# A change to a kernel

A Trainium2 kernel in Tile for eight cores. Each change is traced through the code before it is run; then its result is given, and at the end why.

## The reference

~~~python
import jax, jax.numpy as jnp
from jax import lax
import numpy as np
D_MODEL = 2048
BATCH = 1
SEQ = 1024
DEPTH = 1
PLE_DIM = 256
D_MIX = D_MODEL
D_GLA = D_MIX // 2
D_SB = D_MIX - D_GLA
GLA_HEADS = 4
GLA_DK = (D_GLA // 2) // GLA_HEADS
GLA_DV = D_GLA // GLA_HEADS
GLA_GATE_RANK = 16
GLA_TAU = 16.0
GLA_CHUNK = 64
SB_HEADS = 8
SB_DH = D_SB // SB_HEADS
SB_BLOCK = 128
EPS = 1e-6
GLA_QK = GLA_HEADS * GLA_DK
SPLITS = [GLA_QK, GLA_QK, D_GLA, D_GLA, GLA_GATE_RANK, D_SB, D_SB, D_SB, D_SB]
D_IN = sum(SPLITS)
kernel_name = "hybrid_gla_stickbreaking_parallel_heads"
def rmsnorm(x, g):
    xf = x.astype(jnp.float32)
    return xf * lax.rsqrt(jnp.mean(xf * xf, axis=-1, keepdims=True) + EPS) * g.astype(jnp.float32)
def gla_chunked(q, k, v, log_a):
    B, S, H, dk = q.shape
    dv = v.shape[-1]
    C = GLA_CHUNK
    n = S // C
    def to_chunks(t):
        return t.astype(jnp.float32).reshape(B, n, C, H, t.shape[-1]).transpose(1, 0, 3, 2, 4)
    qc = to_chunks(q) * (dk ** -0.5)
    kc = to_chunks(k)
    vc = to_chunks(v)
    bc = jnp.cumsum(to_chunks(log_a), axis=3)
    causal = jnp.tril(jnp.ones((C, C), dtype=bool))[None, None, :, :, None]
    def step(state, inp):
        qi, ki, vi, bi = inp
        inter = jnp.einsum('bhcd,bhde->bhce', qi * jnp.exp(bi), state)
        diff = bi[:, :, :, None, :] - bi[:, :, None, :, :]
        decay = jnp.exp(jnp.where(causal, diff, -jnp.inf))
        scores = jnp.einsum('bhid,bhjd,bhijd->bhij', qi, ki, decay)
        intra = jnp.einsum('bhij,bhje->bhie', scores, vi)
        b_last = bi[:, :, -1:, :]
        new_state = state * jnp.exp(b_last)[:, :, 0, :, None] + jnp.einsum(
            'bhcd,bhce->bhde', ki * jnp.exp(b_last - bi), vi)
        return new_state, inter + intra
    s0 = jnp.zeros((B, H, dk, dv), jnp.float32)
    _, out = lax.scan(step, s0, (qc, kc, vc, bc))
    return out.transpose(1, 0, 3, 2, 4).reshape(B, S, H, dv)
def stick_breaking(q, k, v):
    S = q.shape[2]
    scale = q.shape[-1] ** -0.5
    qf, kf, vf = (t.astype(jnp.float32) for t in (q, k, v))
    outs = []
    for blk in range(S // SB_BLOCK):
        t0 = blk * SB_BLOCK
        t1 = t0 + SB_BLOCK
        z = jnp.einsum('bhtd,bhsd->bhts', qf[:, :, t0:t1], kf[:, :, :t1]) * scale
        t_idx = jnp.arange(t0, t1)[:, None]
        s_idx = jnp.arange(t1)[None, :]
        before = s_idx < t_idx
        log_keep = jnp.where(before, jax.nn.log_sigmoid(-z), 0.0)
        suffix = lax.cumsum(log_keep, axis=3, reverse=True) - log_keep
        w = jnp.where(before, jnp.exp(jax.nn.log_sigmoid(z) + suffix), 0.0)
        outs.append(jnp.einsum('bhts,bhsd->bhtd', w, vf[:, :, :t1]))
    return jnp.concatenate(outs, axis=2)
def setup_float32(seed: int = 0) -> dict:
    key = jax.random.key(0)
    ks = jax.random.split(key, 12)
    f32 = jnp.float32
    x = jax.random.normal(ks[0], (BATCH, SEQ, D_MODEL), f32)
    p = jax.random.normal(ks[1], (DEPTH, BATCH, SEQ, PLE_DIM), f32)
    g_pre = 1.0 + 0.02 * jax.random.normal(ks[2], (DEPTH, D_MODEL), f32)
    w_in = jax.random.normal(ks[3], (DEPTH, D_MODEL, D_IN), f32) * D_MODEL ** -0.5
    w_a2 = jax.random.normal(ks[4], (DEPTH, GLA_GATE_RANK, GLA_QK), f32) * GLA_GATE_RANK ** -0.5
    b_a = 0.1 * jax.random.normal(ks[5], (DEPTH, GLA_QK), f32)
    g_gla_head = 1.0 + 0.02 * jax.random.normal(ks[6], (DEPTH, GLA_DV), f32)
    w_out = jax.random.normal(ks[7], (DEPTH, D_MIX, D_MODEL), f32) * D_MIX ** -0.5
    g_post = 1.0 + 0.02 * jax.random.normal(ks[8], (DEPTH, D_MODEL), f32)
    w_ple_gate = jax.random.normal(ks[9], (DEPTH, D_MODEL, D_MODEL), f32) * D_MODEL ** -0.5
    b_ple_gate = 0.02 * jax.random.normal(ks[10], (DEPTH, D_MODEL), f32)
    w_ple_proj = jax.random.normal(ks[11], (DEPTH, PLE_DIM, D_MODEL), f32) * PLE_DIM ** -0.5
    return {"x": x, "p": p, "g_pre": g_pre, "w_in": w_in, "w_a2": w_a2, "b_a": b_a,
            "g_gla_head": g_gla_head, "w_out": w_out, "g_post": g_post,
            "w_ple_gate": w_ple_gate, "b_ple_gate": b_ple_gate, "w_ple_proj": w_ple_proj}
def reference_float32(x, p, g_pre, w_in, w_a2, b_a, g_gla_head, w_out, g_post,
              w_ple_gate, b_ple_gate, w_ple_proj):
    B, S, _ = x.shape
    out_dtype = x.dtype
    h_res = x.astype(jnp.float32)
    offsets = np.cumsum(SPLITS)[:-1].tolist()
    for i in range(DEPTH):
        h = rmsnorm(h_res, g_pre[i])
        u = h @ w_in[i].astype(jnp.float32)
        (gq, gk, gv, g_gate, g_lr, sq, sk, sv, s_gate) = jnp.split(u, offsets, axis=-1)
        log_a = jax.nn.log_sigmoid(g_lr @ w_a2[i].astype(jnp.float32) + b_a[i]) / GLA_TAU
        o_gla = gla_chunked(gq.reshape(B, S, GLA_HEADS, GLA_DK),
                            gk.reshape(B, S, GLA_HEADS, GLA_DK),
                            gv.reshape(B, S, GLA_HEADS, GLA_DV),
                            log_a.reshape(B, S, GLA_HEADS, GLA_DK))
        o_gla = rmsnorm(o_gla, g_gla_head[i]).reshape(B, S, D_GLA) * jax.nn.silu(g_gate)
        def heads(t):
            return t.reshape(B, S, SB_HEADS, SB_DH).transpose(0, 2, 1, 3)
        o_sb = stick_breaking(heads(sq), heads(sk), heads(sv))
        o_sb = o_sb.transpose(0, 2, 1, 3).reshape(B, S, D_SB) * jax.nn.silu(s_gate)
        mix = jnp.concatenate([o_gla, o_sb], axis=-1) @ w_out[i].astype(jnp.float32)
        h_res = h_res + rmsnorm(mix, g_post[i])
        gate = jax.nn.sigmoid(h_res @ w_ple_gate[i].astype(jnp.float32) + b_ple_gate[i])
        h_res = h_res + gate * (p[i].astype(jnp.float32) @ w_ple_proj[i].astype(jnp.float32))
    return h_res.astype(out_dtype)
_drawn_inputs = setup_float32
def setup_float32(seed=0):
    import zlib
    import numpy as np
    out = dict(_drawn_inputs(seed))
    spreads = {}
    factors = {}
    for name, (base, spread) in spreads.items():
        noise = np.random.default_rng([zlib.crc32(name.encode()), seed]).standard_normal(out[name].shape)
        drawn = base * np.exp(spread * noise) if base else spread * noise
        out[name] = __import__('jax').numpy.asarray(drawn.astype(out[name].dtype))
    for name, factor in factors.items():
        out[name] = (out[name] * factor).astype(out[name].dtype)
    return out
def setup_inputs():
    return {k: jnp.asarray(v).astype(jnp.bfloat16) for k, v in setup_float32(0).items()}
def reference(**inputs):
    out = reference_float32(**{k: v.astype(jnp.float32) for k, v in inputs.items()})
    return jax.tree.map(lambda v: v.astype(jnp.bfloat16), out)
~~~

## The kernel

This version passes the check below. Parts that the changes do not touch are left out, as marked.

~~~python
import concourse.bass as bass
from concourse import mybir
from concourse.kernels.custom_comms.mesh import (
    tile_mesh_alltoall_device,
)
from concourse.libnrt import CoreAddress, get_dma_mask_from_physical, logical_to_physical_core_id
from contextlib import ExitStack
F32 = mybir.dt.float32
BF = mybir.dt.bfloat16
ACT = mybir.ActivationFunctionType
OP = mybir.AluOpType
GROUPS = [list(range(8))]
P = 128
EPS = 1e-6
KB = 1024
CL = 1e17
def input_shard_spec():
    return {
# ... lines 19 to 21 left out
        "g_gla_head": (None, "hbm"),
    }
def kernel(tc, ins, outs):
    with ExitStack() as es:
        build(tc, ins, outs, es)
def route(arm, dst):
    base = arm.logical - arm.logical % 8
    phys = logical_to_physical_core_id(base + dst, arm.node_id_4)
    to = CoreAddress.from_physical(phys)
    return to.pnc, to.rid, get_dma_mask_from_physical(arm.pa.phys % 128, phys % 128)
def route_in(arm, src, dst):
    base = arm.logical - arm.logical % 8
    a = logical_to_physical_core_id(base + src, arm.node_id_4)
    b = logical_to_physical_core_id(base + dst, arm.node_id_4)
    return get_dma_mask_from_physical(a % 128, b % 128)
class Filler:
    def __init__(self):
        self.q = []
    def add(self, g):
        self.q.append(g)
    def run(self, n):
        while n > 0 and self.q:
            try:
                next(self.q[0])
                n -= 1
            except StopIteration:
                self.q.pop(0)
    def drain(self):
        self.run(10 ** 9)
    def drain_first(self, k):
        left = len(self.q) - k
        while len(self.q) > max(left, 0):
            try:
                next(self.q[0])
            except StopIteration:
                self.q.pop(0)
def build(tc, ins, outs, es):
    nc = tc.nc
    x, p_in, w_in = ins["x"], ins["p"], ins["w_in"]
    out = outs[0]
    pid = nc.sync.partition_id()
    head = pid // 2
    const = es.enter_context(tc.tile_pool(name="const", bufs=1))
    big = es.enter_context(tc.tile_pool(name="big", bufs=1))
    att = es.enter_context(tc.tile_pool(name="att", bufs=1))
    work = es.enter_context(tc.tile_pool(name="work", bufs=2))
    mmp = es.enter_context(tc.tile_pool(name="mm", bufs=4, space=bass.MemoryType.PSUM))
    zzp = es.enter_context(tc.tile_pool(name="zz", bufs=2, space=bass.MemoryType.PSUM))
    trp = es.enter_context(tc.tile_pool(name="tr", bufs=1, space=bass.MemoryType.PSUM))
    pop = es.enter_context(tc.tile_pool(name="po", bufs=1, space=bass.MemoryType.PSUM))
# ... lines 72 to 124 stand in the diff
    zreg = nc.gpsimd.to_reg(0.0)
    nc.gpsimd.affine_select(ident[:], ones_pp[:], [[-1, P]], OP.is_equal, zreg, base=0, channel_multiplier=1)
    mhalf = const.tile([P, 4], F32, name="mhalf")
    nc.gpsimd.memset(mhalf[:], -0.5)
    identf = const.tile([P, P], F32, name="identf")
    nc.gpsimd.tensor_copy(identf[:], ident[:])
    onesf = const.tile([P, P], F32, name="onesf")
    nc.gpsimd.memset(onesf[:], 1.0)
    pen0 = work.tile([P, P], BF, name="pen0", bufs=1)
    nc.gpsimd.memset(pen0[:], -1e30)
    pen = const.tile([P, P], BF, name="pen")
    nc.gpsimd.affine_select(pen[:], pen0[:], [[1, P]], OP.is_ge, zreg, base=0, channel_multiplier=-1)
    keep = const.tile([P, P], BF, name="keep")
    nc.gpsimd.affine_select(keep[:], ones_pp[:], [[1, P]], OP.is_ge, zreg, base=0, channel_multiplier=-1)
    zeros = const.tile([P, 1], BF, name="zeros")
    nc.gpsimd.memset(zeros[:], 0.0)
    cmask = const.tile([P, 4, P], BF, name="cmask")
    nc.gpsimd.memset(cmask[:], 1.0)
    nc.gpsimd.memset(cmask[:, :, 0:1], 0.0)
    S = att.tile([P, 8, P], BF, name="S")
    nc.gpsimd.memset(S[:], 0.0)
    vsb = att.tile([P, 8, P], BF, name="vsb")
    vg = att.tile([P, 8, P], BF, name="vg")
# ... lines 148 to 157 stand in the diff
        nc.vector.tensor_scalar(r[:], ssq, 1.0 / n, EPS, OP.mult, OP.add)
        nc.gpsimd.tensor_tensor(dst, r[:], mhalf[:, 0:width], OP.pow)
    es.enter_context(tc.manual_schedule(engines={mybir.EngineType.PE, mybir.EngineType.SP}))
    gT = trp.tile([P, 16], BF, name="gTp", tag="tr")
# ... lines 162 to 207 stand in the diff
        yield
    def allof(g):
        for _ in g:
            pass
# ... lines 212 to 233 stand in the diff
    B = att.tile([P, 8, P], F32, name="B")
    dec = att.tile([P, 8, 1], F32, name="dec")
    ei = att.tile([P, 8, P], BF, name="ei")
    e0 = att.tile([P, 8, P], BF, name="e0")
    eq = att.tile([P, 8, P], BF, name="eq")
    ek = [att.tile([P, 8, (s + 1) * 32], BF, name=f"ek{s}") for s in range(4)]
    def decay(n):
        tl = trp.tile([16, 512], BF, name="tl", tag="tr")
        sl = slice(n * 512, (n + 1) * 512)
        for i in range(4):
            nc.tensor.transpose(tl[:, i * P:(i + 1) * P], lr[:, n * 4 + i, :], ident[:])
        nc.vector.tensor_copy(lrT[:, sl], tl[:])
    def decay_b(n):
        sl = slice(n * 512, (n + 1) * 512)
        cs = slice(n * 4, (n + 1) * 4)
        pa = mm(512, "pa")
        nc.tensor.matmul(pa[:], wa2[:], lrT[:, sl], start=True, stop=True)
        a1 = big.tile([P, 512], F32, name="a1", tag="g2", bufs=4, offset=121 * KB)
        a2 = big.tile([P, 512], F32, name="a2", tag="g2", bufs=4, offset=121 * KB)
        nc.scalar.activation(a2[:], pa[:], ACT.Abs, bias=ba32[:, 0:1])
        nc.vector.tensor_scalar(a1[:], pa[:], ba32[:, 0:1], 0.0, OP.add, OP.min)
        nc.scalar.activation(a2[:], a2[:], ACT.Exp, scale=-1.0)
        nc.scalar.activation(a2[:], a2[:], ACT.Ln, bias=1.0)
        nc.vector.tensor_tensor(a1[:], a1[:], a2[:], OP.subtract)
        Bn = B[:, cs, :]
        nc.vector.tensor_tensor_scan(Bn.rearrange("p c t -> p (c t)"), cmask[:].rearrange("p c t -> p (c t)"), a1[:], 0.0, OP.mult, OP.add)
        nc.scalar.activation(dec[:, cs, :], Bn[:, :, P - 1:P], ACT.Exp, scale=IT)
        nc.scalar.activation(ei[:, cs, :], Bn, ACT.Exp, scale=IT)
        d0 = big.tile([P, 4, P], F32, name="d0", tag="g2", bufs=4, offset=121 * KB)
        nc.vector.tensor_tensor(d0[:], Bn[:, :, P - 1:P].broadcast_to([P, 4, P]), Bn, OP.subtract)
        nc.scalar.activation(e0[:, cs, :], d0[:], ACT.Exp, scale=IT)
        dq = big.tile([P, 4, P], F32, name="dq", tag="g2", bufs=4, offset=121 * KB)
        for s in range(4):
            ref = Bn[:, :, s * 32 + 15:s * 32 + 16].broadcast_to([P, 4, 32])
            nc.vector.tensor_tensor(dq[:, :, s * 32:(s + 1) * 32], Bn[:, :, s * 32:(s + 1) * 32], ref, OP.subtract)
        nc.scalar.activation(eq[:, cs, :], dq[:], ACT.Exp, scale=IT)
        nc.vector.tensor_scalar(eq[:, cs, :], eq[:, cs, :], CL, None, OP.min)
        for s in range(4):
            wdt = (s + 1) * 32
            ref = Bn[:, :, s * 32 + 15:s * 32 + 16].broadcast_to([P, 4, wdt])
            dk = big.tile([P, 4, wdt], F32, name="dk", tag="g2", bufs=4, offset=121 * KB)
            nc.vector.tensor_tensor(dk[:], ref, Bn[:, :, 0:wdt], OP.subtract)
            e = ek[s][:, cs, :]
# ... lines 277 to 332 stand in the diff
        tp = trp.tile([P, 2, P], BF, name="tpp", tag="tr")
        for k in range(2):
            nc.tensor.transpose(tp[:, k, :], pin[:, k * P:(k + 1) * P], ident[:])
        pT = const.tile([P, 2, P], BF, name="pT")
        nc.vector.tensor_copy(pT[:], tp[:])
        yield
        for n in range(4):
            ps = mm(512, "pw_ps")
            for k in range(2):
                nc.tensor.matmul(ps[:], pT[:, k, :], wple[:, k, n * 512:(n + 1) * 512], start=(k == 0), stop=(k == 1))
            nc.scalar.copy(pw[:, n * 512:(n + 1) * 512], ps[:])
            yield
    osb = big.tile([P, 8, P], BF, name="osb", offset=135 * KB)
    ws, kaps = {}, {}
    def sb_z(i):
        n = (i + 1) * P
        lq = qT[:, i * P:(i + 1) * P]
        kap = big.tile([P, 1024], F32, name="kap", tag="f4", bufs=2, offset=109 * KB)
        beta = big.tile([P, 1024], BF, name="beta", tag="b2", bufs=2, offset=117 * KB)
        for b in range(0, n, 512):
            e = min(n, b + 512)
            z = zzp.tile([P, 512], F32, name="z", tag="zz")
            last = e == n
# ... lines 356 to 363 stand in the diff
        w = big.tile([P, 1024], BF, name="w", tag="w", offset=128 * KB)
        nc.vector.tensor_tensor(w[:, 0:n], beta[:, 0:n], R[:, 2:n + 2], OP.mult)
        ws[i] = w
    wTs = {}
    def sb_t(i):
        w = ws.pop(i)
        tp = trp.tile([P, 8, P], BF, name="tpw", tag="tr")
        for j in range(i + 1):
            nc.tensor.transpose(tp[:, j, :], w[:, j * P:(j + 1) * P], ident[:])
        wT = big.tile([P, 8, P], BF, name="wT", tag="c2", bufs=2, offset=121 * KB)
        nc.scalar.copy(wT[:, 0:i + 1, :], tp[:, 0:i + 1, :])
        wTs[i] = wT
    def sb_pv(i):
        wT = wTs.pop(i)
        po = pop.tile([P, P], F32, name="po", tag="po")
# ... lines 379 to 386 stand in the diff
        nc.vector.tensor_tensor(e0[:], k3, e0[:], OP.mult)
        tp = trp.tile([P, 8, P], BF, name="tpk", tag="tr")
        for c in range(8):
            nc.tensor.transpose(tp[:, c, :], e0[:, c, :], ident[:])
        nc.scalar.copy(ksT[:], tp[:])
        nc.vector.tensor_tensor(eq[:], q3, eq[:], OP.mult)
        for s in range(4):
            wdt = (s + 1) * 32
            nc.vector.tensor_tensor(ek[s][:], k3[:, :, 0:wdt], ek[s][:], OP.mult)
        yield
        stp = None
        for c in range(7):
            if c % 4 == 0:
                pk = mm(512, "pk")
                for d in range(c, min(c + 4, 7)):
                    nc.tensor.matmul(pk[:, (d % 4) * P:(d % 4 + 1) * P], ksT[:, d, :], vg[:, d, :], start=True, stop=True)
            pkc = pk[:, (c % 4) * P:(c % 4 + 1) * P]
            stc = work.tile([P, P], F32, name="stc")
            if c == 0:
                nc.vector.tensor_copy(stc[:], pkc)
            else:
                nc.vector.scalar_tensor_tensor(stc[:], stp[:], dec[:, c, 0:1], pkc, OP.mult, OP.add)
            nc.gpsimd.tensor_copy(stb[:, c, :], stc[:])
            stp = stc
            if c == 3:
                yield
        nc.vector.tensor_tensor(ei[:], q3, ei[:], OP.mult)
        yield
        for hh in range(2):
            S_ps = mm(512, "S_ps")[:].rearrange("p (c j) -> p c j", c=4)
            cs = slice(hh * 4, hh * 4 + 4)
            for s in range(4):
                wdt = (s + 1) * 32
                for c in range(4):
                    cc = hh * 4 + c
                    nc.tensor.matmul(S_ps[0:wdt, c, s * 32:wdt], ek[s][:, cc, :], eq[:, cc, s * 32:wdt], start=True, stop=True)
            for s in range(4):
                wdt = (s + 1) * 32
                if s:
                    nc.scalar.copy(S[0:s * 32, cs, s * 32:wdt], S_ps[0:s * 32, :, s * 32:wdt])
                nc.vector.tensor_tensor(S[s * 32:wdt, cs, s * 32:wdt], S_ps[s * 32:wdt, :, s * 32:wdt],
                                        keep[s * 32:wdt, s * 32:wdt].unsqueeze(1).broadcast_to([32, 4, 32]), OP.mult)
            yield
        yield from gla_out()
    og = big.tile([P, 8, 130], BF, name="og", offset=130 * KB)
    def gla_out():
        for hh in range(2):
            po = mm(512, "pog")[:].rearrange("p (c j) -> p c j", c=4)
            for c4 in range(4):
                c = hh * 4 + c4
                nc.tensor.matmul(po[:, c4, :], S[:, c, :], vg[:, c, :], start=True, stop=(c == 0))
                if c:
                    nc.tensor.matmul(po[:, c4, :], ei[:, c, :], stb[:, c - 1, :], start=False, stop=True)
            for c4 in range(4):
# ... lines 441 to 450 stand in the diff
    wog = [None] * 8
    gof = [44, 48, 52, 56, 73, 65, 69, 32]
    def load_wog(*ks):
        for k in ks:
            wog[k] = big.tile([P, 2048], BF, name=f"wog{k}", offset=gof[k] * KB)
            nc.sync.dma_start(out=wog[k][:], in_=wov[:, k, :])
    wgv = ins["w_ple_gate"][0].rearrange("(k p) c -> p k c", p=P)
    wgs = [None] * 16
# ... lines 459 to 474 stand in the diff
        F.run(fill[st][0])
        if 1 <= st < 9:
            sb_t(order[st - 1])
# ... lines 478 to 504 stand in the diff
    gTt = att.tile([P, 8, P], BF, name="gTt")
    mix = [mm(512, f"mix{n}") for n in range(4)]
    for k in range(8):
        for n in range(4):
            nc.tensor.matmul(mix[n][:], rsb[:, k, :], wos[k][:, n * 512:(n + 1) * 512], start=(k == 0), stop=False)
    bple = big.tile([1, 2048], BF, name="bple", offset=77 * KB)
    nc.sync.dma_start(out=bple[:], in_=ins["b_ple_gate"][0:1, :])
    sq = work.tile([P, 4], F32, name="sq4")
    nc.vector.reduce_sum(sq[:], rg[:, :, 128:130].rearrange("p (h two) o -> p h two o", two=2), axis=mybir.AxisListType.XY)
    rh = work.tile([P, 4], F32, name="rh")
    pow_rstd(rh[:], sq[:], 256, 4, "hd")
    diag = work.tile([P, 4, P], BF, name="diag", bufs=1)
    for h in range(4):
        nc.vector.tensor_scalar(diag[:, h, :], ident[:], rh[:, h:h + 1], None, OP.mult)
    for h in range(2):
        tg = zzp.tile([P, 4, P], F32, name="tg", tag="zz")
        for k in range(4):
            kk = h * 4 + k
            nc.tensor.matmul(tg[:, k, :], rg[:, kk, 0:128], diag[:, kk // 2, :], start=True, stop=True)
        if h == 0:
            nc.vector.tensor_copy(gTt[:, 0:4, :], tg[:])
        else:
            nc.scalar.copy(gTt[:, 4:8, :], tg[:])
    s4 = work.tile([P, 4], F32, name="s4")
    tms = []
    for n in range(4):
        sl = slice(n * 512, (n + 1) * 512)
        for k in range(8):
            nc.tensor.matmul(mix[n][:], gTt[:, k, :], wog[k][:, sl], start=False, stop=(k == 7))
        jk = work.tile([P, 512], BF, name="jk", tag="h2", bufs=1)
        nc.scalar.activation(jk[:], mix[n][:], ACT.Square, accum_out=s4[:, n:n + 1])
        tm = big.tile([P, 512], F32, name=f"tm{n}", offset=(81 + 2 * n) * KB)
        nc.vector.tensor_tensor(tm[:], mix[n][:], gpost[:, sl], OP.mult)
        tms.append(tm)
    s1 = work.tile([P, 1], F32, name="s1")
    nc.vector.reduce_sum(s1[:], s4[:], axis=mybir.AxisListType.X)
    rp = work.tile([P, 1], F32, name="rp")
    pow_rstd(rp[:], s1[:], 2048, 1, "post")
    h_sb = big.tile([P, 2048], BF, name="h_sb", offset=44 * KB)
    hT = big.tile([P, 16, P], BF, name="hT", offset=48 * KB)
    y = big.tile([P, 2048], BF, name="y", offset=52 * KB)
    ga = [mm(512, f"ga{n}") for n in range(4)]
    for n in range(4):
        nc.tensor.matmul(ga[n][:], ones_pp[0:1, :], bple[0:1, n * 512:(n + 1) * 512], start=True, stop=False)
    def gate_mm(n, k):
        nc.tensor.matmul(ga[n][:], hT[:, k, :], wgs[k][:, n * 512:(n + 1) * 512], start=False, stop=(k == 15))
    def gate_out(n):
        sl = slice(n * 512, (n + 1) * 512)
        sgm = work.tile([P, 512], BF, name="sgm", tag="h1")
        nc.scalar.activation(sgm[:], ga[n][:], ACT.Sigmoid)
        t2 = work.tile([P, 512], BF, name="t2")
        nc.vector.tensor_tensor(t2[:], sgm[:], pw[:, sl], OP.mult)
        nc.vector.tensor_tensor(y[:, sl], t2[:], h_sb[:, sl], OP.add)
    def h_chunk(n):
        sl = slice(n * 512, (n + 1) * 512)
        nc.vector.scalar_tensor_tensor(h_sb[:, sl], tms[n][:], rp[:, 0:1], xown[:, sl], OP.mult, OP.add)
        tp = zzp.tile([P, 4, P], BF, name="tph", tag="zz")
        for k in range(4):
            nc.tensor.transpose(tp[:, k, :], h_sb[:, n * 512 + k * P:n * 512 + (k + 1) * P], ident[:])
        nc.scalar.copy(hT[:, n * 4:(n + 1) * 4, :], tp[:])
    every = big.tile([P, 7, 2048], BF, name="every", offset=81 * KB)
    ov = out[0].rearrange("(r p) f -> p r f", p=P)
    with tc.collective(replica_groups=GROUPS, shared_outs=[every[:]], sems=4) as cc:
# ... lines 568 to 582 left out
        for arm in tc.SwitchCoreId([mybir.EngineType.Pool, mybir.EngineType.SP], n=512):
            me = arm.logical % 8
            if not me:
                cc.wait_entry_barrier(synchronizes=[every[:]])
            got = sum(bin(route_in(arm, r, 0)).count("1") for r in range(1, 8))
            for n in range(4):
                sl = slice(n * 512, (n + 1) * 512)
                if me:
                    pnc, rid, mask = route(arm, 0)
                    cc.remote_dma(every[:, me - 1, sl], y[:, sl], remote_sem=cc.sems[n], pid=pnc, routing_id=rid, dma_engine_mask=mask)
                else:
                    cc.wait_inc(cc.sems[n], got, acquire=[every[:, :, sl]])
                    nc.sync.dma_start(out=ov[:, 0, sl], in_=y[:, sl])
                    nc.sync.dma_start(out=ov[:, 1:8, sl], in_=every[:, :, sl])
~~~

## The check

Each version is built for the chip and then run in the instruction-level simulator with its race detector on. The run must end, and the outputs must be finite and agree with the reference within bounds. A version can fail by a data race, a semaphore race, a deadlock, NaN or inf, wrong values, a read of memory that it has not written, or a refusal by the build. The simulator fills memory that was never written with NaN and refuses most reads of bytes that still belong to an earlier tile. Tile gives a tile its slot at its first write; tiles of one tag take their slots in the order in which the code first writes them, while other ready work may be reordered; a deadlock over slots is found when the kernel is built.

## Change 1, to the kernel above

~~~diff
--- before.py
+++ after.py
@@ -72,53 +72,32 @@
     def mm(w=512, name="mm"):
         return mmp.tile([P, w], F32, name=name, tag="mm")
     wr = w_in[0].rearrange("(k p) c -> p k c", p=P)
-    def wload(dst, off):
-        nc.sync.dma_start(out=dst, in_=wr[:, :, bass.ds(off, dst.shape[-1])])
-    xt = [big.tile([P, 2048], BF, name=f"x{i}", tag="x", bufs=3, offset=65 * KB) for i in range(8)]
-    def xload(i):
-        nc.sync.dma_start(out=xt[i][:], in_=x[0, i * P:(i + 1) * P, :])
+    def wload(dst, off, k0=0, k1=16):
+        nc.sync.dma_start(out=dst[:, k0:k1, :], in_=wr[:, k0:k1, bass.ds(off, dst.shape[-1])])
+    wG = big.tile([P, 16, 128], BF, name="wG", offset=32 * KB)
+    wsg = big.tile([P, 16, 128], BF, name="wsg", offset=36 * KB)
+    wC = big.tile([P, 16, 128], BF, name="wC", offset=40 * KB)
+    wqk = big.tile([P, 16, 256], BF, name="wqk", offset=44 * KB)
     wA = big.tile([P, 16, 128], BF, name="wA", offset=52 * KB)
     wB = big.tile([P, 16, 144], BF, name="wB", offset=56 * KB)
-    wC = big.tile([P, 16, 128], BF, name="wC", offset=61 * KB)
-    wqk = big.tile([P, 16, 256], BF, name="wqk", offset=44 * KB)
-    wsg = big.tile([P, 16, 128], BF, name="wsg", offset=40 * KB)
-    wgqk = big.tile([P, 16, 256], BF, name="wgqk", offset=32 * KB)
-    xT = big.tile([P, 16, 1024], BF, name="xT", offset=0)
+    xown = big.tile([P, 2048], BF, name="xown", offset=61 * KB)
+    xn = big.tile([P, 2048], BF, name="xn", offset=65 * KB)
+    xs = [big.tile([P, 4, P], BF, name=f"xs{j}", offset=(69 + j) * KB) for j in range(4)]
+    xq = [big.tile([P, 8, 512], BF, name=f"xq{j}", offset=8 * j * KB) for j in range(4)]
     gprow = const.tile([16, P], BF, name="gprow")
-    xload(0)
     nc.scalar.dma_start(out=gprow[:], in_=ins["g_pre"][0].rearrange("(k p) -> k p", p=P))
-    xload(1)
-    wload(wA[:], pid * P + 5136)
-    xload(2)
-    xload(3)
-    wload(wB[:, :, 0:128], pid * P + 1024)
-    nc.sync.dma_start(out=wB[:, :, 128:144], in_=wr[:, :, 3072:3088])
+    for h in range(2):
+        nc.sync.dma_start(out=xown[:, h * 1024:(h + 1) * 1024], in_=x[0, bass.ds(pid * P, P), h * 1024:(h + 1) * 1024])
     wa2 = const.tile([16, P], BF, name="wa2")
     nc.scalar.dma_start(out=wa2[:], in_=ins["w_a2"][0])
     ba = const.tile([P, 1], BF, name="ba")
     nc.scalar.dma_start(out=ba[:], in_=ins["b_a"][0].rearrange("(p o) -> p o", o=1))
-    xload(4)
-    xload(5)
-    wload(wqk[:, :, 0:128], pid * P + 3088)
-    xload(6)
-    wload(wqk[:, :, 128:256], pid * P + 4112)
-    xload(7)
-    wload(wsg[:], pid * P + 6160)
-    wload(wgqk[:, :, 0:128], head * P)
-    wload(wgqk[:, :, 128:256], head * P + 512)
-    wload(wC[:], pid * P + 2048)
-    ghead = const.tile([P, P], BF, name="ghead")
-    nc.sync.dma_start(out=ghead[:], in_=ins["g_gla_head"][0:1, :].broadcast_to([P, P]))
-    pin = const.tile([P, 256], BF, name="pin")
-    nc.sync.dma_start(out=pin[:], in_=p_in[0, 0])
-    wov = ins["w_out"][0].rearrange("(k p) c -> p k c", p=P)
-    wos = [big.tile([P, 2048], BF, name=f"wos{k}", offset=(77 + 4 * k) * KB) for k in range(8)]
-    for k in range(3):
-        nc.sync.dma_start(out=wos[k][:], in_=wov[:, 8 + k, :])
-    wple = big.tile([P, 2, 2048], BF, name="wple", offset=65 * KB)
-    nc.sync.dma_start(out=wple[:], in_=ins["w_ple_proj"][0].rearrange("(k p) c -> p k c", p=P))
-    for k in range(3, 8):
-        nc.sync.dma_start(out=wos[k][:], in_=wov[:, 8 + k, :])
+    def wpiece(j):
+        wload(wA, pid * P + 5136, 4 * j, 4 * j + 4)
+        wload(wB[:, :, 0:128], pid * P + 1024, 4 * j, 4 * j + 4)
+        nc.sync.dma_start(out=wB[:, 4 * j:4 * j + 4, 128:144], in_=wr[:, 4 * j:4 * j + 4, 3072:3088])
+        wload(wG, head * P + (pid % 2) * 512, 4 * j, 4 * j + 4)
+    wpiece(0)
     ident = const.tile([P, P], BF, name="ident")
     ones_pp = const.tile([P, P], BF, name="ones_pp")
     nc.gpsimd.memset(ones_pp[:], 1.0)
@@ -148,10 +127,6 @@
     gateg = att.tile([P, 8, P], BF, name="gateg")
     lrT = att.tile([16, 1024], BF, name="lrT")
     lr = att.tile([P, 8, 16], BF, name="lr")
-    rs = const.tile([P, 8], F32, name="rs")
-    rsp = const.tile([P, 8], F32, name="rsp")
-    rsn = const.tile([P, 8], F32, name="rsn")
-    rrow = att.tile([P, 1024], F32, name="rrow")
     scale = float(128 ** -0.5)
     def pow_rstd(dst, ssq, n, width, name):
         r = work.tile([P, width], F32, name=name)
@@ -162,46 +137,57 @@
     nc.tensor.transpose(gT[:], gprow[:], ident[0:16, 0:16])
     gpre = const.tile([P, 16], BF, name="gpre")
     nc.vector.tensor_copy(gpre[:], gT[:])
-    rr = [None]
-    def xnorm(i):
-        ss = work.tile([P, 1], F32, name="ss")
-        junk = big.tile([P, 2048], BF, name="junk", tag="junk", offset=117 * KB)
-        nc.scalar.activation(junk[:], xt[i][:], ACT.Square, accum_out=ss[:])
-        pow_rstd(rs[:, i:i + 1], ss[:], 2048, 1, "pre")
-        nc.gpsimd.tensor_scalar(rsp[:, i:i + 1], rs[:, i:i + 1], scale, None, OP.mult)
-        nc.gpsimd.tensor_scalar(rsn[:, i:i + 1], rs[:, i:i + 1], -scale, None, OP.mult)
-    def xprep(i, h):
-        tp = zzp.tile([P, 8, P], BF, name="tp", tag="zz")
-        for k in range(8):
-            nc.tensor.transpose(tp[:, k, :], xt[i][:, (h * 8 + k) * P:(h * 8 + k + 1) * P], ident[:])
-        dst = xT[:, h * 8:(h + 1) * 8, i * P:(i + 1) * P]
-        nc.vector.tensor_tensor(dst, tp[:], gpre[:, h * 8:(h + 1) * 8].unsqueeze(2).broadcast_to([P, 8, P]), OP.mult)
-        if h == 1:
-            xnorm(i)
-    def rrow_part(i):
-        dg = work.tile([P, P], F32, name="dg")
-        nc.vector.tensor_scalar(dg[:], identf[:], rs[:, i:i + 1], None, OP.mult)
-        if i % 4 == 0:
-            rr[0] = pop.tile([P, 512], F32, name="rr", tag="po")
-        nc.tensor.matmul(rr[0][:, (i % 4) * P:(i % 4 + 1) * P], onesf[:], dg[:], start=True, stop=True)
-        if i % 4 == 3:
-            nc.scalar.copy(rrow[:, (i - 3) * P:(i + 1) * P], rr[0][:])
+    sx = work.tile([P, 4], F32, name="sx")
+    junk = big.tile([P, 2048], BF, name="junk", offset=117 * KB)
+    nc.scalar.activation(junk[:, 0:1024], xown[:, 0:1024], ACT.Square, accum_out=sx[:, 0:1])
+    nc.scalar.activation(junk[:, 1024:1536], xown[:, 1024:1536], ACT.Square, accum_out=sx[:, 1:2])
+    nc.vector.scalar_tensor_tensor(junk[:, 1536:2048], xown[:, 1536:2048], 1.0, xown[:, 1536:2048], OP.mult, OP.mult, accum_out=sx[:, 2:3])
+    sx1 = work.tile([P, 1], F32, name="sx1")
+    nc.vector.reduce_sum(sx1[:], sx[:, 0:3], axis=mybir.AxisListType.X)
+    rs = work.tile([P, 1], F32, name="rs")
+    pow_rstd(rs[:], sx1[:], 2048, 1, "pre")
+    with tc.collective(replica_groups=GROUPS, shared_outs=[t[:] for t in xq], sems=4) as cc:
+        for j in range(4):
+            sl = slice(j * 512, (j + 1) * 512)
+            nc.vector.tensor_scalar(xn[:, sl], xown[:, sl], rs[:, 0:1], None, OP.mult)
+            tp = (zzp if j < 2 else (trp if j == 2 else pop)).tile([P, 4, P], BF, name="tp", tag=("zz", "zz", "tr", "po")[j])
+            for k in range(4):
+                nc.tensor.transpose(tp[:, k, :], xn[:, (j * 4 + k) * P:(j * 4 + k + 1) * P], ident[:])
+            nc.vector.tensor_tensor(xs[j][:], tp[:], gpre[:, j * 4:j * 4 + 4].unsqueeze(2).broadcast_to([P, 4, P]), OP.mult)
+            cc.remote_dma_broadcast_einops(xq[j][:], xs[j][:].rearrange("p k t -> p (k t)"), remote_sem=cc.sems[j], repeat="R p f -> S p R f")
+        for j in range(4):
+            cc.wait_inc(cc.sems[j], 16, acquire=[xq[j][:]])
+    gate_t = const.tile([1, 8], BF, name="gate_t")
+    for j in range(1, 4):
+        nc.sync.dma_start(out=gate_t[0:1, 2 * j:2 * j + 2], in_=xs[j - 1][0:1, 0, 0:2])
+        wpiece(j)
+    wload(wqk[:, :, 0:128], pid * P + 3088)
+    wload(wqk[:, :, 128:256], pid * P + 4112)
+    wload(wsg, pid * P + 6160)
+    wload(wC, pid * P + 2048)
+    ghead = const.tile([P, P], BF, name="ghead")
+    nc.sync.dma_start(out=ghead[:], in_=ins["g_gla_head"][0:1, :].broadcast_to([P, P]))
+    pin = const.tile([P, 256], BF, name="pin")
+    nc.sync.dma_start(out=pin[:], in_=p_in[0, 0])
+    wple = big.tile([P, 2, 2048], BF, name="wple", offset=65 * KB)
+    nc.sync.dma_start(out=wple[:], in_=ins["w_ple_proj"][0].rearrange("(k p) c -> p k c", p=P))
+    wov = ins["w_out"][0].rearrange("(k p) c -> p k c", p=P)
+    wos = [big.tile([P, 2048], BF, name=f"wos{k}", offset=(77 + 4 * k) * KB) for k in range(8)]
+    for k in range(8):
+        nc.sync.dma_start(out=wos[k][:], in_=wov[:, 8 + k, :])
+    def xl(i, k):
+        return xq[k // 4][:, i, (k % 4) * P:(k % 4 + 1) * P]
+    def xr(n, k):
+        return xq[k // 4][:, 4 * n:4 * n + 4, (k % 4) * P:(k % 4 + 1) * P]
     def projN(wt, i, width):
         ps = mm(width, "psN")
         for k in range(16):
-            nc.tensor.matmul(ps[:], xT[:, k, i * P:(i + 1) * P], wt[:, k, :], start=(k == 0), stop=(k == 15))
+            nc.tensor.matmul(ps[:], xl(i, k), wt[:, k, :], start=(k == 0), stop=(k == 15))
         return ps
-    def projA(i):
-        ps = projN(wA, i, 128)
-        nc.scalar.mul(vsb[:, i, :], ps[:], rs[:, i:i + 1])
-    def projB(i):
-        ps = projN(wB, i, 144)
-        nc.scalar.mul(vg[:, i, :], ps[:, 0:128], rs[:, i:i + 1])
-        nc.scalar.mul(lr[:, i, :], ps[:, 128:144], rs[:, i:i + 1])
     def genT(wt, c0, n, evac):
         ps = mm(512, "psT")
         for k in range(16):
-            nc.tensor.matmul(ps[:], wt[:, k, c0:c0 + P], xT[:, k, n * 512:(n + 1) * 512], start=(k == 0), stop=(k == 15))
+            nc.tensor.matmul(ps[:].rearrange("p (r t) -> p r t", r=4), wt[:, k, c0:c0 + P], xr(n, k), start=(k == 0), stop=(k == 15))
             if k % 4 == 3 and k < 15:
                 yield
         evac(ps, slice(n * 512, (n + 1) * 512))
@@ -212,22 +198,16 @@
     qT = att.tile([P, 1024], BF, name="qT")
     kT = att.tile([P, 1024], BF, name="kT")
     sgT = big.tile([P, 1024], BF, name="sgT", offset=137 * KB)
-    gqT = att.tile([P, 1024], BF, name="gqT")
-    gkT = att.tile([P, 1024], BF, name="gkT")
+    mine = att.tile([P, 1024], BF, name="mine")
+    gqk = att.tile([P, 2, 1024], BF, name="gqk")
     def ev_q(ps, sl):
         nc.scalar.copy(qT[:, sl], ps[:])
     def ev_k(ps, sl):
-        nc.vector.tensor_tensor(kT[:, sl], ps[:], rrow[:, sl], OP.mult)
-    def ev_gq(ps, sl):
-        nc.scalar.mul(gqT[:, sl], ps[:], scale)
-    def ev_gk(ps, sl):
-        nc.vector.tensor_tensor(gkT[:, sl], ps[:], rrow[:, sl], OP.mult)
+        nc.vector.tensor_copy(kT[:, sl], ps[:])
     def ev_sg(ps, sl):
-        u = work.tile([P, 512], BF, name="u", tag="h1")
-        nc.vector.tensor_tensor(u[:], ps[:], rrow[:, sl], OP.mult)
         sg = work.tile([P, 512], BF, name="sgs", tag="h2", bufs=1)
-        nc.scalar.activation(sg[:], u[:], ACT.Sigmoid)
-        nc.vector.tensor_tensor(sgT[:, sl], u[:], sg[:], OP.mult)
+        nc.scalar.activation(sg[:], ps[:], ACT.Sigmoid)
+        nc.vector.tensor_tensor(sgT[:, sl], ps[:], sg[:], OP.mult)
     ba32 = const.tile([P, 1], F32, name="ba32")
     nc.vector.tensor_copy(ba32[:], ba[:])
     IT = 1.0 / 16.0
@@ -277,56 +257,53 @@
             nc.scalar.activation(e, dk[:], ACT.Exp, scale=IT)
             nc.vector.tensor_scalar(e[:, :, s * 32:wdt], e[:, :, s * 32:wdt], CL, None, OP.min)
     nc.scalar.preload_act_table_set("natural_log_exp_and_others")
-    def xt2(i):
-        xprep(i, 0)
-        xprep(i, 1)
-    def B_(i):
-        projB(i)
-        rrow_part(i)
-    xt2(0)
-    xt2(1)
-    projA(0)
-    projA(1)
-    xt2(2)
-    xt2(3)
-    projA(2)
-    projA(3)
-    B_(0)
-    B_(1)
-    xt2(4)
-    B_(2)
-    B_(3)
-    xt2(5)
-    projA(4)
-    projA(5)
-    B_(4)
-    xt2(6)
-    B_(5)
-    xt2(7)
-    projA(6)
-    decay(0)
-    B_(6)
-    decay_b(0)
-    projA(7)
-    B_(7)
-    gq = genT(wqk, 0, 0, ev_q)
-    next(gq)
-    decay(1)
-    next(gq)
-    decay_b(1)
+    with tc.collective(replica_groups=GROUPS, shared_outs=[gqk[:]], sems=1, stream="gqk") as cc:
+        psA = [mm(512, f"psA{h}") for h in range(2)]
+        psG = [mm(512, f"psG{h}") for h in range(2)]
+        psB = [zzp.tile([P, 3, 144], F32, name="psB", tag="zz") for _ in range(2)] + [pop.tile([P, 3, 144], F32, name="psB2", tag="po")]
+        for k in range(16):
+            st, sp = k == 0, k == 15
+            for n in range(2):
+                nc.tensor.matmul(psG[n][:].rearrange("p (r t) -> p r t", r=4), wG[:, k, :], xr(n, k), start=st, stop=sp)
+            for i in range(8):
+                nc.tensor.matmul(psB[i // 3][:, i % 3, :], xl(i, k), wB[:, k, :], start=st, stop=sp, skip_group_check=True)
+            for i in range(8):
+                nc.tensor.matmul(psA[i // 4][:, (i % 4) * P:(i % 4 + 1) * P], xl(i, k), wA[:, k, :], start=st, stop=sp, skip_group_check=True)
+        for b in range(3):
+            c = min(3, 8 - 3 * b)
+            nc.scalar.copy(lr[:, 3 * b:3 * b + c, :], psB[b][:, 0:c, 128:144])
+        nc.scalar.copy(mine[:, 0:512], psG[0][:])
+        nc.vector.tensor_copy(mine[:, 512:1024], psG[1][:])
+        for b in range(3):
+            c = min(3, 8 - 3 * b)
+            nc.vector.tensor_copy(vg[:, 3 * b:3 * b + c, :], psB[b][:, 0:c, 0:128])
+        gq = genT(wqk, 0, 0, ev_q)
+        next(gq)
+        decay(0)
+        decay(1)
+        next(gq)
+        decay_b(0)
+        decay_b(1)
+        for h in range(2):
+            nc.scalar.copy(vsb[:, 4 * h:4 * h + 4, :].rearrange("p i d -> p (i d)"), psA[h][:])
+        for arm in tc.SwitchCoreId([mybir.EngineType.Pool], n=512):
+            me = arm.logical % 8
+            par = me % 2
+            pnc, rid, mask = route(arm, me ^ 1)
+            cc.remote_dma(gqk[:, par, :], mine[:], remote_sem=cc.sems[0], pid=pnc, routing_id=rid, dma_engine_mask=mask)
+            nc.gpsimd.tensor_copy(gqk[:, par, :], mine[:])
+            cc.wait_inc(cc.sems[0], bin(route_in(arm, me ^ 1, me)).count("1"), acquire=[gqk[:, 1 - par, :]])
     allof(gq)
     allof(genT(wqk, 128, 0, ev_k))
     allof(genT(wqk, 0, 1, ev_q))
     allof(genT(wqk, 128, 1, ev_k))
     def genC(i):
         ps = projN(wC, i, 128)
-        u = work.tile([P, P], BF, name="uc")
-        nc.vector.tensor_scalar(u[:], ps[:], rs[:, i:i + 1], None, OP.mult)
         sg = work.tile([P, P], BF, name="sgc")
-        nc.scalar.activation(sg[:], u[:], ACT.Sigmoid)
+        nc.scalar.activation(sg[:], ps[:], ACT.Sigmoid)
         gt = work.tile([P, P], BF, name="gtc")
-        nc.gpsimd.tensor_tensor(gt[:], u[:], ghead[:], OP.mult)
-        nc.vector.tensor_tensor(gateg[:, i, :], gt[:], sg[:], OP.mult)
+        nc.vector.tensor_tensor(gt[:], ps[:], ghead[:], OP.mult)
+        nc.gpsimd.tensor_tensor(gateg[:, i, :], gt[:], sg[:], OP.mult)
         yield
     pw = att.tile([P, 2048], BF, name="pw")
     def gen_pw():
@@ -356,8 +333,8 @@
             nc.tensor.matmul(z[:, 0:e - b], lq, kT[:, b:e], start=True, stop=not last, skip_group_check=True)
             if last:
                 nc.tensor.matmul(z[:, n - P - b:n - b], ident[:], pen[:], start=False, stop=True, skip_group_check=True)
-            nc.scalar.activation(kap[:, b:e], z[:, 0:e - b], ACT.Sigmoid, scale=rsn[:, i:i + 1])
-            nc.scalar.activation(beta[:, b:e], z[:, 0:e - b], ACT.Sigmoid, scale=rsp[:, i:i + 1])
+            nc.scalar.activation(kap[:, b:e], z[:, 0:e - b], ACT.Sigmoid, scale=-scale)
+            nc.scalar.activation(beta[:, b:e], z[:, 0:e - b], ACT.Sigmoid, scale=scale)
         R = big.tile([P, 1026], BF, name="R", tag="R", offset=125 * KB)
         nc.gpsimd.memset(R[:, n + 1:n + 2], 1.0)
         nc.vector.tensor_tensor_scan(R[:, 1:n + 1][:, ::-1], kap[:, 0:n][:, ::-1], zeros[:, 0:1].broadcast_to([P, n]), 1.0, OP.mult, OP.add)
@@ -379,8 +356,8 @@
         for j in range(i + 1):
             nc.tensor.matmul(po[:], vsb[:, j, :], wT[:, j, :], start=(j == 0), stop=(j == i))
         nc.scalar.copy(osb[:, i, :], po[:])
-    q3 = gqT[:].rearrange("p (c t) -> p c t", c=8)
-    k3 = gkT[:].rearrange("p (c t) -> p c t", c=8)
+    q3 = gqk[:, 0, :].rearrange("p (c t) -> p c t", c=8)
+    k3 = gqk[:, 1, :].rearrange("p (c t) -> p c t", c=8)
     ksT = att.tile([P, 8, P], BF, name="ksT")
     stb = big.tile([P, 8, P], BF, name="stb", offset=132 * KB + 512)
     def gla_gen():
@@ -441,10 +418,10 @@
                 c = hh * 4 + c4
                 junk2 = work.tile([P, P], BF, name="junk2")
                 ssg = work.tile([P, 1], F32, name="ssg")
-                nc.scalar.activation(junk2[:], po[:, c4, :], ACT.Square, scale=rs[:, c:c + 1], accum_out=ssg[:])
+                nc.scalar.activation(junk2[:], po[:, c4, :], ACT.Square, scale=scale, accum_out=ssg[:])
                 nc.gpsimd.tensor_copy(og[:, c, 128:129], ssg[:])
                 nc.gpsimd.tensor_tensor(og[:, c, 129:130], ssg[:], og[:, c, 128:129], OP.subtract)
-                nc.vector.scalar_tensor_tensor(og[:, c, 0:128], po[:, c4, :], rs[:, c:c + 1], gateg[:, c, :], OP.mult, OP.mult)
+                nc.vector.scalar_tensor_tensor(og[:, c, 0:128], po[:, c4, :], scale, gateg[:, c, :], OP.mult, OP.mult)
             yield
     rsb = att.tile([P, 8, P], BF, name="rsb")
     rg = att.tile([P, 8, 130], BF, name="rg")
@@ -459,16 +436,17 @@
     def load_wg(k, off):
         wgs[k] = big.tile([P, 2048], BF, name=f"wg{k}", offset=off)
         nc.sync.dma_start(out=wgs[k][:], in_=wgv[:, k, :])
-    load_wog(2, 3, 4, 0, 1)
+    load_wog(4, 2, 3, 7, 0, 1)
     F = Filler()
     F.add(gen_pw())
     for n in range(2):
         F.add(genT(wsg, 0, n, ev_sg))
-    for n in range(2):
-        F.add(genT(wgqk, 0, n, ev_gq))
-        F.add(genT(wgqk, 128, n, ev_gk))
-    fill = [(3, 2), (2, 2), (2, 2), (2, 1), (2, 1), (2, 1), (1, 1), (1, 1), (1, 1), (1, 0)]
+    for i in range(8):
+        F.add(genC(i))
+    fill = [(6, 1), (2, 1), (1, 1), (1, 1), (1, 1), (1, 1), (1, 0), (0, 0), (0, 0), (0, 0)]
     order = [7, 6, 5, 4, 3, 2, 1, 0]
+    G = gla_gen()
+    gst = {4: 1, 6: 1, 7: 1, 8: 1, 9: 1}
     for st in range(10):
         if st < 8:
             sb_z(order[st])
@@ -478,27 +456,25 @@
         F.run(fill[st][1])
         if st >= 2:
             sb_pv(order[st - 2])
-        if st == 2:
+        for _ in range(gst.get(st, 0)):
+            next(G, None)
+        if st == 1:
             load_wog(5, 6)
-        if st == 4:
-            load_wg(0, 40 * KB)
-    F.drain()
-    load_wog(7)
-    load_wg(1, 36 * KB)
+        if st == 5:
+            load_wg(0, 36 * KB)
     of = osb[:].rearrange("p c t -> p (c t)")
     nc.vector.tensor_tensor(of, of, sgT[:], OP.mult)
     tile_mesh_alltoall_device(tc, rsb[:], osb[:], replica_groups=GROUPS)
-    xown = big.tile([P, 2048], BF, name="xown", offset=135 * KB)
-    nc.sync.dma_start(out=xown[:], in_=x[0, bass.ds(pid * P, P), :])
+    gpost = big.tile([P, 2048], BF, name="gpost", offset=135 * KB)
+    nc.sync.dma_start(out=gpost[:], in_=ins["g_post"][0:1, :].broadcast_to([P, 2048]))
     for k in range(5):
         load_wg(2 + k, (109 + 4 * k) * KB)
-    for i in range(8):
-        F.add(genC(i))
-    for _ in gla_gen():
+    F.run(2)
+    for _ in G:
         F.run(2)
+    F.drain()
     tile_mesh_alltoall_device(tc, rg[:], og[:], replica_groups=GROUPS)
-    gpost = big.tile([P, 2048], BF, name="gpost", offset=61 * KB)
-    nc.sync.dma_start(out=gpost[:], in_=ins["g_post"][0:1, :].broadcast_to([P, 2048]))
+    load_wg(1, 40 * KB)
     load_wg(7, 130 * KB + 512)
     for k in range(8):
         load_wg(8 + k, 4 * k * KB)
~~~

### Trace

1. Hunks in the diff's order.
 - Loads: the x tiles and `xT` go. `xown`, `xn`, `xs`, `xq`, `wG` come in at fixed offsets, and weights arrive in `wpiece(j)`.
 - State: `rs`, `rsp`, `rsn` as [P, 8] and `rrow` go.
 - Normalisation: each core normalises its own 128 rows, transposes into `tp` (tags zz, zz, tr, po) and broadcasts `xs[j]` into `xq[j]` on `cc.sems[j]`, waited to 16.
 - Evacuations lose the `rs` factor. `gqT`/`gkT` become `mine` and `gqk`.
 - Projections: one k-outer loop fills `psG`, `psB`, `psA` in seven banks, then a pair exchange fills `gqk`.
 - Attention and GLA: `scale` replaces the per-row scales; `q3`/`k3` come from `gqk`.
 - Tail: fill table, GLA interleaving, load positions, and `gpost` at 135 KB.

2. SBUF offsets. `xq` is 0–32, `wG` 32–36, `wsg` 36–40, `wC` 40–44, `wqk` 44–52, `wA` 52–56, `wB` 56–60.5, `xown` 61–65, `xn` 65–69, `xs` 69–73 KB. None overlap. `wple` later takes 65–73 over `xn` and `xs`, after their uses in code order. How the send from `xs` is held against that load depends on the builder's tracking of remote sends, which the Trainium skill does not state. `junk` at 117–121 KB precedes the tag b2 tiles. In the small pools `rrow` frees 4 KB and `mine` adds 2 KB, so growth is not the issue.

3. Does the broadcast give the right x? `xn` is `xown` times `rs`; the sums are 1024 + 512 + 512 columns in `sx[:, 0:3]`, and column 3 is not read. `tp` is transposed, multiplied by `gpre`, and lands as `xq[j][:, r, kk*128+t]`. `xl(5, 6)` reads `xq[1][:, 5, 256:384]`, which is row block 5, feature block 6. `xr(1, 6)` reads rows 4 to 7 of the same block, shape [P, 4, 128], matching the output rearranged with r=4. The indices agree. The count 16 for the broadcast rests on a helper whose body is not printed.

4. Does the pair exchange put q and k in place? `wG` starts at column `head * P + (pid % 2) * 512`. Core 0 takes 0, core 1 takes 512, core 7 takes 384 + 512. Even cores hold q and odd cores k. Each writes `gqk[:, par, :]` locally and at `me ^ 1`, so half 0 is q and half 1 is k on both. Local and remote writes hit different halves, and the wait counts the bits of the incoming mask. The q scale is now absent from `gqk`; `gla_out` applies it in both the Square and the output product, and both GLA terms are linear in q. That closes on `po[:, c4, :], scale, gateg[:, c, :]`.

5. PSUM slots. Tag mm has 4 slots: two `psA`, two `psG`. Tag zz holds two `psB`, tag po the third. Each `psB` is 3 × 144 × 4 = 1728 bytes, under 2 KiB. `psT` and the `pa` tiles need mm slots. `psG` is read out by the `mine` copies, and the `psA` copies depend only on finished matmuls while ACT is not in the manual schedule. No cycle appears.

6. Are the accumulation groups inside those banks safe? The loop has `for k in range(16): st, sp = k == 0, k == 15` outermost, and inside:
 `nc.tensor.matmul(psB[i // 3][:, i % 3, :], xl(i, k), wB[:, k, :], start=st, stop=sp, skip_group_check=True)`.
 So `psB[0]` takes i = 0, 1, 2 at columns 0–143, 144–287, 288–431 of one bank, over all 128 partitions. `psA[0]` takes i = 0..3 at four ranges of 128 columns in one bank.
 By the Trainium skill's PSUM page, the matmul that begins a group clears the written bits of the whole 2 KiB bank in the quadrants it writes, keeping the data, and then sets bits only for its own columns.

7. First trip, k = 0, in `psB[0]`. i = 0 starts: bits set on 0–143. i = 1 starts: the bank is cleared, bits on 144–287. i = 2 starts: cleared again, bits on 288–431 only. The bank holds three k = 0 products, but two have clear bits.
 Trip k = 1: i = 0 has start False, its bits are clear, so it overwrites the k = 0 product and sets the bits. i = 1 does the same. i = 2 finds its bits set and adds.
 Trip k = 8 and trip k = 15: all bits are set, all add.
 End: i = 0 and i = 1 hold the sum over k = 1..15; i = 2 holds all sixteen.

8. The same run over the other banks. `psB[1]` loses k = 0 for i = 3 and 4, keeps 5. `psB[2]` has i = 6, 7: loses 6, keeps 7. `psA[0]` loses it for i = 0, 1, 2 and `psA[1]` for 4, 5, 6. `psG[n]` has a bank per n and one group each, so it is whole. Could matmul order rescue this? PE is manually scheduled and the skill says matmuls complete in program order, so the clearing happens on every schedule. `skip_group_check=True` changes no bit. Different from this, `pk` and `S_ps` use single-matmul groups, and `gla_out` finishes each group before the next start, so a clear there loses nothing.

9. Size of the loss. The missing block is 128 of 2048 features, a sixteenth of the variance: about 25% relative error in the affected `vsb`, `vg` and `lr` rows. `vsb` covers six of eight row blocks, `vg` and `lr` five of eight. These feed both attention halves, and `mix` is normalised and added to the residual at unit scale. The values stay finite, since an overwrite leaves ordinary products. `lr` enters through log-sigmoid, also finite.

10. Remaining places. Fill counts: `gen_pw` yields 5, two `genT` 4 each, eight `genC` 1 each, 21 in all. Stage 0 runs 7, so `wple` is consumed before `load_wog(5, 6)` at stage 1. By stage 5, 18 have run, so `wsg` is done (13) before `load_wg(0, 36 * KB)`. Stage 6 makes 19 and `F.run(2)` makes 21, before `G` resumes. `G` has had 5 of 7 yields, so `gla_out` starts with all of `gateg` written. `wC` at 40 KB and `xq` are reloaded only after `F.drain()`. In `genC` the PSUM operand is read by ACT and VectorE, while GpSimd takes `gt` and `sg` from SBUF, which is legal.

11. Weighing. The cleared bits in `psA` and `psB` are certain on every schedule and raise no error. The send from `xs` against the `wple` load is only a possibility. The forecast is finite outputs that differ from the reference, because most v and gate rows lack their first contraction block.

Verdict before the run: it gives wrong values (chance of passing: 5 in 100).

### Result

The version gave wrong values.

~~~text
AssertionError: relative error 1.389798e-01 > 2e-2
assert 0.13897976415245333 < 0.02
~~~

## Trying a fix

Steps 6 to 8 found this fault: interleaved groups in `psB` and `psA` each start at k = 0 and clear their bank. The message's relative error 1.389798e-01 against 2e-2 fits finite sums without their first block. The repair tried here begins each bank once.

~~~diff
--- before.py
+++ after.py
@@ -267,7 +267,7 @@
                 nc.tensor.matmul(psG[n][:].rearrange("p (r t) -> p r t", r=4), wG[:, k, :], xr(n, k), start=st, stop=sp)
             for i in range(8):
-                nc.tensor.matmul(psB[i // 3][:, i % 3, :], xl(i, k), wB[:, k, :], start=st, stop=sp, skip_group_check=True)
+                nc.tensor.matmul(psB[i // 3][:, i % 3, :], xl(i, k), wB[:, k, :], start=(st and i % 3 == 0), stop=sp, skip_group_check=True)
             for i in range(8):
-                nc.tensor.matmul(psA[i // 4][:, (i % 4) * P:(i % 4 + 1) * P], xl(i, k), wA[:, k, :], start=st, stop=sp, skip_group_check=True)
+                nc.tensor.matmul(psA[i // 4][:, (i % 4) * P:(i % 4 + 1) * P], xl(i, k), wA[:, k, :], start=(st and i % 4 == 0), stop=sp, skip_group_check=True)
         for b in range(3):
             c = min(3, 8 - 3 * b)
~~~

The first matmul in each bank clears its bits. The other k = 0 matmuls use disjoint columns with clear bits, so they overwrite stale data, and every later trip adds. PE order is manual, so the starting matmul stays first. No tile, slot or count changes. The remaining risk is a second numerical fault hidden under the error of 0.139, but the indices, the scales and the pair exchange close in the trace, so a pass is likely. Chance of passing: 90 in 100.

The patched version passed the check.

The run confirms that the two `start=` arguments were the whole of what the check refused. The patched version was not run on a chip. The patch cures the fault: each bank of `psB` and `psA` is cleared once, by the first matmul issued in it. It adds no order, gives up no overlap and no part of the change, and the printed code shows no other place that needs it.

## Why change 1 failed

The deciding rule is the Trainium skill's PSUM page: a starting matmul clears the written bits of the whole 2 KiB bank in the quadrants it writes and leaves the data, so of several groups open at once in one bank and quadrant, on disjoint columns, only the first matmul issued there may start. By the same page a chip would give wrong numbers with no error (not run). Before the change each `projN` call took its own `mm` tile and finished its one group there.

The trace in hindsight. The forecast before the run was right, and by the real cause. Steps 6 to 8 decided it, and they hold: the banks, the three-group run and the surviving groups recount correctly. Step 9's 25% is for affected rows, and the reported error is for the whole output, so the two do not conflict.

Step 3 left the count of 16 to an unprinted helper; the broadcast here, with `repeat=` into the SBUF tiles `xq[j]`, is a push in which each of the 8 senders adds 2 to every receiver's semaphore, so 16 is right. Step 2's doubt, the send from `xs` against the `wple` load, stands unchanged in the patched version and was not reported; that settles nothing about a chip.

To carry over. When a contraction loop is moved outside several accumulation groups that share a PSUM bank and quadrant, check, by running k = 0 and k = 1 over the written bits, that the groups use disjoint columns and that only the first matmul issued in that bank and quadrant has the start flag, or that the region is zeroed first and no matmul has it.
